# A change to a kernel

A Trainium2 kernel in raw Bass. Each change is traced through the code before it is run; then its result is given, and at the end why.

## The inputs

From the reference program:

~~~python
D_MODEL = 2048
BATCH = 1
SEQ = 256
DEPTH = 2
N_EVEN = (DEPTH + 1) // 2
N_ODD = DEPTH // 2
A_HEAD_DIM = 64
A_HEADS = D_MODEL // 128
A_KV_HEADS = A_HEADS // 8
A_WIDTH = A_HEADS * A_HEAD_DIM
A_KV_WIDTH = A_KV_HEADS * A_HEAD_DIM
WINDOW = 128
A_BLOCK = 128
ROPE_THETA = 10000.0
B_HEAD_DIM = 128
B_HEADS = (D_MODEL // 2) // B_HEAD_DIM
B_WIDTH = B_HEADS * B_HEAD_DIM
B_CHUNK = 16
LB_FLOOR = 1e-30
C_HEAD_DIM = 128
C_HEADS = D_MODEL // C_HEAD_DIM
C_WIDTH = C_HEADS * C_HEAD_DIM
C_BLOCK = 128
EVEN_SPLITS = [A_WIDTH, A_KV_WIDTH, A_KV_WIDTH, A_WIDTH, B_WIDTH, B_WIDTH, B_WIDTH, B_WIDTH]
EVEN_IN = sum(EVEN_SPLITS)
EVEN_MIX = A_WIDTH + B_WIDTH
ODD_IN = 4 * C_WIDTH
EPS = 1e-6
DEPTH_2 = 1
CHUNK = 64
MIX_WIDTH = D_MODEL
SSD_HEAD_DIM = 64
SSD_INNER = MIX_WIDTH // 2
SSD_HEADS = SSD_INNER // SSD_HEAD_DIM
SSD_GROUPS = 2
SSD_STATE = 128
SSD_CONV = 4
SSD_CONV_DIM = SSD_INNER + 2 * SSD_GROUPS * SSD_STATE
FOX_HEAD_DIM = 64
Q_BLOCK = 128
PEER_HEADS = 8
def setup_inputs(seed=0):
    out = dict(first_inputs(seed))
    for name, value in second_inputs(seed + 1).items():
        if name != "x":
            out[name + "_2"] = value
    return out
def setup_inputs(seed=0):
    import zlib
    import numpy as np
    out = dict(_drawn_inputs(seed))
    spreads = {}
    factors = {'q_norm_a': 8.0,
     'k_norm_a': 8.0,
     'sinks_a': 27.459,
     'g_norm_b': 3.469,
     'ln_odd': 2.881,
     'conv_b_2': 2.722,
     'ssd_norm_w_2': 18.788,
     'ln2_w_2': 16.911,
     'lnf_w_2': 7.884,
     'ln1_w_2': 4.268}
    for name, (base, spread) in spreads.items():
        noise = np.random.default_rng([zlib.crc32(name.encode()), seed]).standard_normal(out[name].shape)
        drawn = base * np.exp(spread * noise) if base else spread * noise
        out[name] = __import__('jax').numpy.asarray(drawn.astype(out[name].dtype))
    for name, factor in factors.items():
        out[name] = (out[name] * factor).astype(out[name].dtype)
    return out
~~~

## The kernel

This version passes the check below. Parts that the changes do not touch are left out, as marked.

~~~python
from contextlib import ExitStack
import numpy as np
import concourse.bass as bass
from concourse import mybir
F32 = mybir.dt.float32
F32R = mybir.dt.float32r
U32 = mybir.dt.uint32
BF16 = mybir.dt.bfloat16
ALU = mybir.AluOpType
ACT = mybir.ActivationFunctionType
AX = mybir.AxisListType
P = 128
T = 256
MT = T // P
# ... lines 15 to 23 left out
S_HEADS, S_HD, S_STATE = 16, 64, 128
F_HEADS, F_HD = 16, 64
LEVELS = 7
# ... lines 27 to 40 left out
V_LN = 0
# ... lines 42 to 51 left out
    for phase, rs in (
        ("even_in", [("w_in_even", 0, 512, 2, "tok", 0), ("w_in_even", 1024, 256, 1, "tok", 2),
                     ("w_in_even", 1280, 512, 4, "silu", 3), ("w_in_even", 3328, 512, 2, "chan", 7),
                     ("w_in_even", 4352, 512, 2, "tok", 9), ("w_in_even", 5376, 512, 2, "silu", 11)]),
        ("even_out", [("w_out_even", 0, 512, 4, "res", 0)]),
        ("odd_in", [("w_in_odd", 0, 512, 4, "scaled", 0), ("w_in_odd", 2048, 512, 4, "chan", 4),
# ... lines 58 to 66 left out
        for w, c0, width, n, kind, dest in rs:
# ... lines 68 to 76 left out
NORMED = ("even_in", "odd_in", "two_in", "peer_q")
PHASES = ["even_in", "even_out", "odd_in", "odd_out", "two_in", "two_out", "peer_q"]
def last_tile(phase):
    return max(r["base"] + r["n"] for r in RUNS if r["phase"] == phase) - 1
# ... lines 81 to 85 left out
    whole = t == first_tile(r["phase"]) or t in (last_tile("even_in") - 1, last_tile("even_in"), last_tile("two_in"))
    return r["kind"] in ("chan", "silu", "scaled", "eighth") and not whole
HALVED = [halved(r, i) for r in RUNS for i in range(r["n"])]
PAIR = [0]
for _t in range(N_TILES):
    PAIR.append(PAIR[_t] if HALVED[_t] else 1 - PAIR[_t])
NORM_AT = [8 * first_tile(phase) for phase in NORMED]
# ... lines 93 to 97 left out
TWO_TILE = last_tile("odd_out") + 1
ODD_TILE = last_tile("even_out") + 1
OUT_TILE = first_tile("even_out")
# ... lines 101 to 106 stand in the diff
G_TURN = 8 * TWO_TILE + 29
F_GATE = 8 * TWO_TILE + 31
F_FIRST = 8 * TWO_TILE + 47
# ... lines 110 to 115 stand in the diff
SCORES_OUT_AT = 8 * (Q_TILE + 1) + 6
TOP_FIRST = 8 * (Q_TILE + 1) + 7
# ... lines 118 to 123 left out
def step_at(place, first, every, steps):
    k, r = divmod(place - first, every)
    return k if r == 0 and 0 <= k < steps else None
def over_tiles(eng, phase, body):
    for r in [r for r in RUNS if r["phase"] == phase]:
        for i in range(r["n"]):
            body(r, i, PAIR[r["base"] + i], i == 0)
# ... lines 131 to 133 left out
    def link(self, ins):
        self.n += 1
        ins.then_inc(self.sem, 1)
        self.eng.wait_ge(self.sem, self.n)
def two_blocks(nc, a, out):
    ctx = ExitStack()
    with ctx:
# ... lines 141 to 144 left out
        with ExitStack() as layers:
            def layer_sb(name, shape, dt=F32):
                return layers.enter_context(nc.sbuf_tensor(name, shape, dt))
            HX = layer_sb("HX", [P, 2, KT, T], F32R)
            HH, HL = HX[:, 0, :, :], HX[:, 1, :, :]
            WH = layer_sb("WH", [P, 8, NW], F32R)
            RAW = layer_sb("RAW", [P, 4, 2048])
            WL = layer_sb("WL", [P, 8, NW], F32R)
# ... lines 153 to 155 left out
        with ExitStack() as rounded:
# ... lines 157 to 163 left out
            ROWS = rounded_sb("ROWS", 3 * T)
            rounded_sb("BEFORE_LFL0", 2944 - 3 * T, F32)
            LFL0 = rounded_sb("LFL0", P)
            NEG_R = rounded_sb("NEG_R", P)
            rounded_sb("BEFORE_ONES_R", 640, F32)
            ONES_R = rounded_sb("ONES_R", P)
            ID_R = rounded_sb("ID_R", P)
            LFL1 = rounded_sb("LFL1", P)
        BIG = sb("BIG", [P, 16, 1024])
        WORK = sb("WORK", [P, 4096])
        RDIAG = sb("RDIAG", [P, MT, P])
        YB = sb("YB", [P, 2, T])
        ID = sb("ID", [P, P])
        LE = sb("LE", [P, P])
        GT = sb("GT", [P, P])
        ONES = sb("ONES", [P, P])
# ... lines 180 to 183 left out
        COLS = sb("COLS", [P, V_COLS])
        ROPE = sb("ROPE", [P, 2, MT, 32])
        BC = sb("BC", [P, 208])
        SM = sb("SM", [P, 160])
        DTF = sb("DTF", [P, 2, MT, 16])
        BX = sb("BX", [P, 256])
        AMB = sb("AMB", [P, 512])
        RS = sb("RS", [P, T])
        banks = ctx.enter_context(nc.psum_tensor("bank", [P, 8 * 512], F32))
        bank = [banks[:, 512 * i:512 * (i + 1)] for i in range(8)]
# ... lines 194 to 210 left out
        DSK = SM[:, 0:8]
        bq, bf, bi, bg = BIG[:, 5:7, :], BIG[:, 7:9, :], BIG[:, 9:11, :], BIG[:, 11:13, :]
        even_spare = BIG[:, 13:16, :].rearrange("p a b -> p (a b)")
        MS = even_spare[:, 0:LEVELS * P].rearrange("p (l i) -> p l i", l=LEVELS)
# ... lines 215 to 229 left out
        S_SQ = [BIG[:, 7, :], BIG[:, 8, :]]
        S_RS = [WORK[:, 3456:3712], WORK[:, 3824:4080]]
        ROW_HEAD = [ROWS[:, 0:T], ROWS[:, T:2 * T]]
        ROW_ALL = ROWS[:, 2 * T:3 * T]
        F_COLS, S_COLS = AMB[:, 0:96], AMB[:, 96:192]
        S_BIAS = AMB[:, 192:240]
# ... lines 236 to 246 left out
        S_AEX, S_DT, F_TMP, S_TMP = WORK[:, 3712:3728], WORK[:, 3728:3760], WORK[:, 3760:3792], WORK[:, 3792:3824]
# ... lines 248 to 276 left out
        def _(sp):
            def load_tile(r, i, parity, first):
# ... lines 279 to 281 left out
                for j in range(4):
# ... lines 283 to 290 stand in the diff
                    else:
                        sp.dma_start(dst, src[:, k0:k0 + 4, c]).then_inc(s[f"w_full{j}"], 16)
            for m in range(MT):
# ... lines 294 to 324 left out
            pool.sem_inc(s["masks"], 1)
# ... lines 326 to 372 left out
            pool.sem_inc(s["masks"], 1)
# ... lines 374 to 464 left out
        def _(act):
# ... lines 466 to 471 left out
            def leave(r, i, parity, t):
                kind = r["kind"]
                if HALVED[t]:
                    half_low(r, i, t, 1)
                if kind in ("res", "chan", "scaled", "eighth"):
                    return
                if kind == "silu":
                    act.wait_ge(s["t_scaled"], r["silu"] + i + 1)
                    x = BIG[:, r["dest"] + i, :]
                    act.activation(x, x, ACT.Silu).then_inc(s["tile_free"], 1)
                    return
                act.wait_ge(s["ws_used"], 8 * (t + 1))
                if kind == "gate":
                    act.activation(GATES_T, bank[2 * parity][0:48, 0:T], ACT.Copy).then_inc(s["tile_free"], 1)
                    return
                if kind != "plain":
                    act.wait_ge(s["n_rstd"], NORMED.index(r["phase"]) + 1)
                for b in range(2):
                    ps = bank[2 * parity + b]
                    rstd = SM[:, 20 + b:21 + b]
                    w = r["width"]
                    ins = act.activation(BIG[:, r["dest"] + i, b * 512:b * 512 + w], ps[:, 0:w], ACT.Copy,
                                         scale=rstd if kind == "tok" else 1.0)
                ins.then_inc(s["tile_free"], 1)
# ... lines 496 to 536 left out
            def split_ahead(t, sub):
                if sub % 2 == 0:
                    act.wait_ge(s[f"w_full{sub // 2}"], 16 * (t + 1))
                act.wait_ge(s["ws_used"], 8 * t + (sub - 3))
                raw = RAW[:, sub // 2, :].rearrange("p (k n) -> p k n", k=4)
                k0 = 2 * (sub % 2)
                act.activation(WH[:, 2 * sub:2 * sub + 2, :], raw[:, k0:k0 + 2, :], ACT.Copy).then_inc(s["wh_done"], 1)
            def phase(name):
                over_tiles(act, name, split)
                if name.endswith("out"):
                    pending.pop()
                elif name != "even_in":
                    leave(*pending.pop())
# ... lines 550 to 562 left out
            def xt_out(n, i):
                for g in (2 * i, 2 * i + 1):
                    act.wait_ge(s["n_t"], 8 * n + g + 1)
                    for kk in range(2):
                        kt = 2 * g + kk
                        act.activation(XT[:, kt, :], bank[4 + g % 4][:, kk * T:(kk + 1) * T], ACT.Copy,
                                       scale=COLS[:, V_LN + 16 * n + kt:V_LN + 16 * n + kt + 1])\
                            .then_inc(s["n_xt"], 1)
# ... lines 571 to 576 left out
                act.wait_ge(s["tile_free"], NORM_AT[n] // 8)
                square_chunk(n, 3)
            def norm_high(n, first=0):
                for g in range(first, 8):
                    act.wait_ge(s["n_t"], 8 * n + g + 1)
                    for kk in range(2):
                        kt = 2 * g + kk
                        act.activation(HH[:, kt, :], bank[4 + g % 4][:, kk * T:(kk + 1) * T], ACT.Copy,
                                       scale=COLS[:, V_LN + 16 * n + kt:V_LN + 16 * n + kt + 1])\
                            .then_inc(s["n_h"], 1)
            def heads_high(c):
                act.wait_ge(s["y_ready"], c + 4)
# ... lines 589 to 594 stand in the diff
            def y_high_four(kt, tile):
                act.wait_ge(s["y_ready"], 8)
                act.wait_ge(s["ws_used"], 8 * OUT_TILE)
                act.activation(HH[:, kt:kt + 4, :], tile.rearrange("p (b t) -> p b t", t=T), ACT.Copy)\
# ... lines 599 to 602 left out
            def a_copy(g):
                act.wait_ge(s["qk_t"], g + 1)
                dst = qT[:, 2 * g:2 * g + 2, :] if g < 4 else kT[:, :, :]
# ... lines 606 to 657 left out
                    act.wait_ge(s["tile_free"], 8 + c)
# ... lines 659 to 691 left out
            def scores_out(i):
                for m in range(MT):
                    act.wait_ge(s["q_s"], 2 * i + m + 1)
                    act.activation(SC[:, m, i * NW:(i + 1) * NW], bank[2 * PAIR[Q_TILE + i] + m], ACT.Copy,
                                   scale=SM[:, 20 + m:21 + m])\
                        .then_inc(s["q_sc"], 1)
# ... lines 698 to 716 stand in the diff
                        .then_inc(s["y_h"], 4)
            def odd_high(g):
                act.wait_ge(s["ws_used"], 8 * ODD_OUT)
                act.wait_ge(s["y_ready"], 16 + 4 * (g + 1))
# ... lines 721 to 727 stand in the diff
                    odd_high(3)
                if place == A_PREPARE:
                    act.wait_ge(s["masks"], 2)
# ... lines 731 to 742 left out
                i = step_at(place, B_GATES, 4, 6)
                if i is not None:
                    gates_step(i)
# ... lines 746 to 763 stand in the diff
                        act.wait_ge(s["r_row"], n + 1)
                        act.activation(RS[:, :], bank[4][:, 0:T], ACT.Copy).then_inc(s["r_set"], 1)
                i = step_at(place, C_FIRST + C_ACT_LAG, 3, C_STEPS)
# ... lines 767 to 879 left out
            for sub in range(3):
                split_ahead(ODD_OUT, sub)
            odd_high(0)
# ... lines 883 to 905 stand in the diff
            def gate_exp(m, i, pairs):
                act.wait_ge(s["tk_e"], 4 * m + i + pairs)
                cols = GATE[:, m * PICKS + 32 * i:m * PICKS + 32 * (i + pairs)]
                act.activation(cols, cols, ACT.Exp).then_inc(s["tk_g"], pairs)
# ... lines 910 to 951 left out
        def _(dve):
            ch = Chain(dve, s["dve_chain"])
            link = ch.link
            pending = []
            def leave_half(r, i, t, half):
                dve.wait_ge(s["r_set"], NORMED.index(r["phase"]) + 1)
                dve.wait_ge(s["low_out"], 2 * sum(HALVED[:t]) + half + 1)
                dst = half_dst(r, i, half)
                link(dve.tensor_tensor(dst, half_sums(t, half, 0), dst, ALU.add))
                rs = RS[:, :].unsqueeze(1).broadcast_to([P, 2, T])
                if r["kind"] in ("chan", "silu"):
                    ins = dve.tensor_tensor(dst, dst, rs, ALU.mult)
                else:
# ... lines 965 to 971 stand in the diff
                if r["kind"] in ("chan", "silu", "scaled", "eighth"):
                    dve.wait_ge(s["r_set"], NORMED.index(r["phase"]) + 1)
                    dve.wait_ge(s["ws_used"], 8 * (t + 1))
                    rs = RS[:, :].unsqueeze(1).broadcast_to([P, 2, T])
                    for b in range(2):
                        dst = BIG[:, r["dest"] + i, b * 512:(b + 1) * 512].rearrange("p (c t) -> p c t", c=2)
                        ps = bank[2 * parity + b].rearrange("p (c t) -> p c t", c=2)
                        if r["kind"] in ("chan", "silu"):
                            ins = dve.tensor_tensor(dst, ps, rs, ALU.mult)
                        else:
                            by = float(C_HD if r["kind"] == "scaled" else F_HD) ** -0.5
                            ins = dve.scalar_tensor_tensor(dst, ps, by, rs, ALU.mult, ALU.mult)
                    ins.then_inc(s["t_scaled" if r["kind"] == "silu" else "tile_free"], 1)
# ... lines 985 to 991 stand in the diff
                ins.then_inc(s["tile_free"], 1)
            def split(r, i, parity, first):
                t = r["base"] + i
                w = r["width"]
# ... lines 996 to 1002 stand in the diff
                    if sub < AHEAD.get(t, 0):
# ... lines 1004 to 1010 left out
                    k0 = 2 * (sub % 2)
                    sl = 2 * (sub % 4)
                    dve.tensor_tensor(WL[:, sl:sl + 2, 0:w], raw[:, k0:k0 + 2, 0:w],
# ... lines 1014 to 1019 stand in the diff
                dve.wait_ge(s["wh_done"], 8 * t + sub + 1)
                raw = RAW[:, sub // 2, :].rearrange("p (k n) -> p k n", k=4)
                k0 = 2 * (sub % 2)
                dve.tensor_tensor(WL[:, 2 * sub:2 * sub + 2, :], raw[:, k0:k0 + 2, :],
                                  WH[:, 2 * sub:2 * sub + 2, :].bitcast(F32), ALU.subtract).then_inc(s["wl_done"], 1)
            def phase(name):
                over_tiles(dve, name, split)
                if not name.endswith("out") and name != "even_in":
                    leave(*pending.pop())
# ... lines 1029 to 1063 left out
            def y_low_eight(c, kt, tiles):
                dve.wait_ge(s["y_h"], c + 8)
                dve.tensor_tensor(HL[:, kt:kt + 8, :], tiles.rearrange("p a (b t) -> p (a b) t", t=T),
                                  HH[:, kt:kt + 8, :].bitcast(F32), ALU.subtract).then_inc(s["y_l"], 8)
                dve.wait_ge(s["y_l"], c + 8)
# ... lines 1069 to 1080 left out
                    dve.wait_ge(s["tile_free"], 3)
# ... lines 1082 to 1232 left out
                dve.wait_ge(s["tile_free"], ODD_TILE + 13 + g)
                dve.wait_ge(s["c_out"], 4 * (g + 1))
                dve.tensor_tensor(BIG[:, g, :], BIG[:, g, :], BIG[:, 12 + g, :], ALU.mult).then_inc(s["y_ready"], 4)
# ... lines 1236 to 1244 left out
                dve.tensor_tensor(lo, bank[5][32:48, 0:T], lo.bitcast(F32), ALU.subtract).then_inc(s["r_lo"], 1)
# ... lines 1246 to 1316 left out
            def group_low(c, g):
                dve.wait_ge(s["y_h"], c + 4 * (g + 1))
                dve.tensor_tensor(HL[:, 4 * g:4 * g + 4, :], BIG[:, g, :].rearrange("p (b t) -> p b t", t=T),
                                  HH[:, 4 * g:4 * g + 4, :].bitcast(F32), ALU.subtract).then_inc(s["y_l"], 4)
            def ssd_scale(g):
                dve.wait_ge(s["s_rs"], g + 1)
                for j in range(4 * g, 4 * g + 4):
# ... lines 1324 to 1329 stand in the diff
                if place == 8 * ODD_OUT + 4:
# ... lines 1331 to 1344 stand in the diff
                    decays_low(1)
                step = step_at(place, TOP_FIRST, 2, TOP_INSIDE)
                if step is not None:
# ... lines 1348 to 1409 left out
                    dve.wait_ge(s["tile_free"], TWO_TILE + 8 + k // 4)
# ... lines 1411 to 1442 left out
                dve.tensor_tensor(chan(11, h), y, chan(11, h), ALU.mult).then_inc(s["y_ready"], 1)
# ... lines 1444 to 1467 left out
            for sub in range(3):
                split_ahead(ODD_OUT, sub)
            leave(*pending.pop())
# ... lines 1471 to 1518 stand in the diff
                dve.wait_ge(s["tk_g"], 4 * m + i + pairs)
# ... lines 1520 to 1592 left out
        def _(pe):
            def mm(dst, lhsT, rhs, start, stop):
# ... lines 1595 to 1604 stand in the diff
                        pe.wait_ge(s["half_left"], sum(HALVED[:t]))
                    elif sub == 0 and t >= 2:
                        pe.wait_ge(s["tile_free"], t - 1)
                    if sub == 4 and HALVED[t]:
                        pe.wait_ge(s["tile_free"], t)
# ... lines 1610 to 1627 left out
                    for kk in range(2):
                        kt = 2 * sub + kk
                        sl = 2 * (sub % 4) + kk
                        last = kt == KT - 1
                        if toks:
# ... lines 1633 to 1654 stand in the diff
                    if g >= 4 and n == 0:
                        pe.wait_ge(s["n_l"], 2 * (g - 3))
                    elif g >= 4:
                        pe.wait_ge(s["n_xt"], 12 * (n - 1) + 2 * (g - 3))
                    for kk in range(2):
                        for m in range(MT):
                            c0 = (2 * g + kk) * P
# ... lines 1662 to 1664 left out
            def phase(name):
                over_tiles(pe, name, tile)
                if not name.endswith("out") and name != "even_in":
                    pe.wait_ge(s["tile_free"], last_tile(name) + 1)
# ... lines 1669 to 1726 left out
                    pe.wait_ge(s["tile_free"], TWO_TILE + 5)
# ... lines 1728 to 1734 left out
                    pe.wait_ge(s["tile_free"], TWO_TILE + 6 + h // 8)
# ... lines 1736 to 1745 left out
                        pe.wait_ge(s["tile_free"], ODD_TILE + 8)
# ... lines 1747 to 1761 left out
                        pe.wait_ge(s["tile_free"], ODD_TILE + 9 + h // 4)
# ... lines 1763 to 1774 left out
            def level_sums(u):
# ... lines 1776 to 1788 left out
                dst = bank[1].rearrange("p (a b) -> p a b", b=256) if m else bank[1] if u else bank[3]
                mm(dst, LFT[:, m, :], ends, True, False)
                mm(dst, LFL[m], ends, False, True).then_inc(s["b_es"], 1)
            def square_sums(h):
# ... lines 1793 to 1795 left out
                mm(bank[5 + 2 * (h % 2)][:, T:2 * T], ONES[:, :], BSQ, True, True).then_inc(s["b_ss"], 1)
# ... lines 1797 to 1804 stand in the diff
                pe.wait_ge(s["k_in"], 32)
# ... lines 1806 to 1809 left out
            def scores(i):
                pe.wait_ge(s["k_c"], 4)
                pe.wait_ge(s["tile_free"], Q_TILE + i + 1)
                for m in range(MT):
                    ps = bank[2 * PAIR[Q_TILE + i] + m]
                    for j in range(4):
                        f = 4 * i + j
                        ins = mm(ps[:, j * P:(j + 1) * P], chan(0, f)[:, m * P:(m + 1) * P], keys_t[:, f, :], True, True)
# ... lines 1818 to 1825 stand in the diff
                        pe.wait_ge(s["tile_free"], NORM_AT[n] // 8)
                        norm_t(n, (6, 7))
                for n in range(3):
                    if place == RS_AT[n]:
                        pe.wait_ge(s["masks"], 2)
# ... lines 1831 to 1841 left out
                    square_sums(B_HEADS - 1)
# ... lines 1843 to 1850 stand in the diff
                if i is not None:
                    scores(i)
                i = step_at(place, C_FIRST, 3, C_STEPS)
# ... lines 1854 to 1879 left out
                    pe.wait_ge(s["tile_free"], TWO_TILE + 3)
# ... lines 1881 to 1941 left out
                    values(i - 1)
# ... lines 1943 to 1991 stand in the diff
            for k, n in enumerate(ON_PE):
# ... lines 1993 to 2027 left out
~~~

## The check

Each version is built for the chip and then run in the instruction-level simulator with its race detector on. The run must end, and the outputs must be finite and agree with the reference within bounds. A version can fail by a data race, a semaphore race, a deadlock, NaN or inf, wrong values, a read of memory that it has not written, or a refusal by the build. The simulator fills memory that was never written with NaN and refuses most reads of bytes that still belong to an earlier tile.

## Change 1, to the kernel above

~~~diff
--- before.py
+++ after.py
@@ -101,6 +101,10 @@
 ODD_OUT = first_tile("odd_out")
 TWO_OUT = first_tile("two_out")
 AHEAD = {OUT_TILE: 4, ODD_OUT: 3, TWO_OUT: 4}
+TURN_AT = {n: tuple(NORM_AT[n] - 21 + 8 * i for i in range(3)) for n in (1, 2)}
+TURN_AT[3] = (8 * (TWO_OUT + 2) + 2, 8 * (TWO_OUT + 2) + 6, 8 * (TWO_OUT + 3) + 3)
+SQUARE_AT = {n: tuple(NORM_AT[n] - 18 + 8 * j for j in range(3)) for n in (1, 2)}
+SQUARE_AT[3] = (8 * (TWO_OUT + 2) + 3, 8 * (TWO_OUT + 2) + 7, 8 * (TWO_OUT + 3) + 6)
 C_FIRST = 8 * ODD_TILE + 70
 C_STEPS = C_HEADS + 3
 C_ACT_LAG, C_DVE_LAG = 2, 3
@@ -110,6 +114,8 @@
 S_GATE = 8 * TWO_TILE + 70
 S_CONV = 8 * TWO_TILE + 78
 S_ROWS = 8 * TWO_TILE + 90
+S_TURN, S_CB_AT = 8 * TWO_TILE + 91, 8 * TWO_TILE + 94
+SSD_LAG = 2
 Q_TILE = last_tile("two_out") + 1
 KEYS_AT = 8 * (Q_TILE + 1)
 SCORES_AT = 8 * (Q_TILE + 1) + 1
@@ -283,8 +289,12 @@
                     if r["base"] > 0 or not first:
                         sp.wait_ge(s["wl_done"], 8 * (t - 1) + (4 + j + 1 if HALVED[t - 1] else 2 * (j + 1)))
                     dst = RAW[:, j, :].rearrange("p (k n) -> p k n", k=4)[:, :, 0:r["width"]]
-                    c = bass.ds(r["c0"] + i * r["width"], r["width"])
-                    k0 = 4 * ((j + 2) % 4) if r["phase"] == "two_out" else 4 * j
+                    k0, col = 4 * j, i
+                    if t == TWO_OUT - 1:
+                        k0 = 4 * ((j + 2) % 4)
+                    elif t in (TWO_OUT, TWO_OUT + 1):
+                        k0, col = 4 * (j % 2) + (8 if t == TWO_OUT else 0), j // 2
+                    c = bass.ds(r["c0"] + col * r["width"], r["width"])
                     if r["kind"] == "gate":
                         sp.dma_start(dst[:, :, 0:32], src[:, 4 * j:4 * j + 4, 2560:2592]).then_inc(s[f"w_gate{j}"], 16)
                         sp.dma_start(dst[:, :, 32:48], src[:, 4 * j:4 * j + 4, 5648:5664]).then_inc(s[f"w_full{j}"], 16)
@@ -589,6 +599,7 @@
                 act.activation(HH[:, c:c + 4, :], BIG[:, 9 + c // 4, :].rearrange("p (b t) -> p b t", t=T), ACT.Copy)\
                     .then_inc(s["y_h"], 4)
             def y_high_eight(c, kt, tiles):
+                act.wait_ge(s["ws_used"], 8 * (TWO_OUT - 1) + 4)
                 act.wait_ge(s["y_ready"], c + 8)
                 act.activation(HH[:, kt:kt + 8, :], tiles.rearrange("p a (b t) -> p (a b) t", t=T), ACT.Copy)\
                     .then_inc(s["y_h"], 8)
@@ -698,19 +709,36 @@
             def group_squares(g):
                 act.wait_ge(s["s_yg"], 4 * (g + 1))
                 act.activation(S_SQ[g], BIG[:, g, :], ACT.Square).then_inc(s["s_sq"], 1)
-            def ssd_tail(place):
-                if place == 8 * TWO_OUT:
+            s_e = WORK[:, 768:1536].rearrange("p (b c) -> p b c", b=2)
+            def ssd_exp(h):
+                act.wait_ge(s["s_seg"], h + 1)
+                if h >= 2:
+                    act.wait_ge(s["s_l"], h - 1)
+                for c in range(3):
+                    ins = act.activation(s_e[:, h % 2, c * P:(c + 1) * P], bank[4 + h % 2][:, c * P:(c + 1) * P], ACT.Exp,
+                                         bias=S_BIAS[:, 16 * c + h:16 * c + h + 1])
+                ins.then_inc(s["s_ex"], 1)
+            def ssd_beside(place):
+                k = step_at(place, 8 * TWO_OUT + 4, 1, 4)
+                if k is not None:
+                    if k == 0:
+                        act.wait_ge(s["r_hi"], 2)
+                    for h in range(4 * k, 4 * k + 4):
+                        ssd_exp(h)
+                        if h == 13:
+                            group_squares(0)
+                if place == 8 * (TWO_OUT + 1):
+                    group_squares(1)
                     fetch_ln()
-                    group_squares(1)
-                if place == 8 * TWO_OUT + 3:
+                if place == 8 * (TWO_OUT + 1) + 1:
                     for g in range(2):
                         act.wait_ge(s["s_ss"], g + 1)
-                        act.activation(S_RS[g], bank[6 + g][:, 0:T], ACT.Ln, bias=SM[:, 22:23], scale=1.0 / 512)\
+                        act.activation(S_RS[g], bank[6 + g][:, T:2 * T], ACT.Ln, bias=SM[:, 22:23], scale=1.0 / 512)\
                             .then_inc(s["s_lnrs"], 1)
                     for g in range(2):
                         act.wait_ge(s["s_lnrs"], g + 1)
                         act.activation(S_RS[g], S_RS[g], ACT.Exp, scale=-0.5).then_inc(s["s_rs"], 1)
-                g = step_at(place, 8 * TWO_OUT + 5, 1, 2)
+                g = step_at(place, 8 * (TWO_OUT + 1) + 2, 1, 2)
                 if g is not None:
                     act.wait_ge(s["y_ready"], 44 + 4 * g)
                     act.activation(HH[:, 4 * g:4 * g + 4, :], BIG[:, g, :].rearrange("p (b t) -> p b t", t=T), ACT.Copy)\
@@ -721,7 +749,7 @@
                 act.activation(HH[:, 4 * g:4 * g + 4, :], BIG[:, g, :].rearrange("p (b t) -> p b t", t=T), ACT.Copy)\
                     .then_inc(s["y_h"], 4)
             def beside(place):
-                ssd_tail(place)
+                ssd_beside(place)
                 if place == 8 * ODD_OUT + 4:
                     odd_high(2)
                 if place == 8 * ODD_OUT + 5:
@@ -746,18 +774,16 @@
                 if place == NORM_AT[0] + 3:
                     rms(0, big_scratch)
                 for n, phase_ in ((1, "even_out"), (2, "odd_out"), (3, "two_out")):
-                    i = step_at(place, NORM_AT[n] - 17, 8, 3)
-                    if i is not None:
-                        xt_out(n, i)
+                    if place - 4 in TURN_AT[n]:
+                        xt_out(n, TURN_AT[n].index(place - 4))
                     if place == NORM_AT[n] + 3:
                         norm_parts(n)
                     if place == NORM_AT[n] + 4:
                         fetch_ln()
                         rms_end(n)
-                    t0 = last_tile(phase_) - 3
-                    j = step_at(place, 8 * (t0 + 1) + 6, 8, 3)
-                    if j is not None:
-                        act.wait_ge(s["tile_free"], t0 + j + 1)
+                    if place in SQUARE_AT[n]:
+                        j = SQUARE_AT[n].index(place)
+                        act.wait_ge(s["tile_free"], last_tile(phase_) - 2 + j)
                         square_chunk(n, j)
                 for n in range(3):
                     if place == RS_AT[n] + 2:
@@ -883,23 +909,10 @@
             odd_high(1)
             leave(*pending.pop())
             phase("odd_out")
-            phase("two_in")
-            sE = WORK[:, 768:1536].rearrange("p (b c) -> p b c", b=2)
-            act.wait_ge(s["r_hi"], 2)
-            for h in range(S_HEADS):
-                if h == 1:
-                    y_high_eight(32, 8, BIG[:, 5:7, :])
-                if h == 12:
-                    group_squares(0)
-                act.wait_ge(s["s_seg"], h + 1)
-                if h >= 2:
-                    act.wait_ge(s["s_l"], h - 1)
-                for c in range(3):
-                    ins = act.activation(sE[:, h % 2, c * P:(c + 1) * P], bank[4 + h % 2][:, c * P:(c + 1) * P], ACT.Exp,
-                                         bias=S_BIAS[:, 16 * c + h:16 * c + h + 1])
-                ins.then_inc(s["s_ex"], 1)
-                if h % 3 == 2 and h < 12:
-                    split_ahead(TWO_OUT, h // 3)
+            over_tiles(act, "two_in", split)
+            y_high_eight(32, 8, BIG[:, 5:7, :])
+            for sub in range(4):
+                split_ahead(TWO_OUT, sub)
             phase("two_out")
             phase("peer_q")
             scores_out(3)
@@ -965,7 +978,7 @@
                     by = float(C_HD if r["kind"] == "scaled" else F_HD) ** -0.5
                     ins = dve.scalar_tensor_tensor(dst, dst, by, rs, ALU.mult, ALU.mult)
                 ins.then_inc(s["half_left" if half == 0 else "t_scaled" if r["kind"] == "silu" else "tile_free"], 1)
-            def leave(r, i, parity, t):
+            def leave(r, i, parity, t, used=None):
                 if HALVED[t]:
                     leave_half(r, i, t, 1)
                     return
@@ -985,7 +998,7 @@
                     return
                 if r["kind"] != "res":
                     return
-                dve.wait_ge(s["ws_used"], 8 * (t + 1))
+                dve.wait_ge(s["ws_used"], used or 8 * (t + 1))
                 for m in range(MT):
                     x = XR[:, m, bass.ds(r["c0"] + i * NW, NW)]
                     ins = dve.tensor_tensor(x, x, bank[2 * parity + m][:, :], ALU.add)
@@ -996,7 +1009,7 @@
                 for sub in range(8):
                     beside(8 * t + sub)
                     if sub == 4:
-                        if not first:
+                        if not first and t != TWO_OUT + 1:
                             leave(r, i - 1, PAIR[t - 1], t - 1)
                         elif pending:
                             leave(*pending.pop())
@@ -1014,6 +1027,8 @@
                                       WH[:, sl:sl + 2, 0:w].bitcast(F32), ALU.subtract).then_inc(s["wl_done"], 1)
                 if HALVED[t]:
                     leave_half(r, i, t, 0)
+                if t == TWO_OUT + 1:
+                    leave(r, 0, PAIR[TWO_OUT], TWO_OUT, used=8 * t + 4)
                 if isinstance(i, int) and i == r["n"] - 1:
                     pending.append((r, i, parity, t))
             def split_ahead(t, sub):
@@ -1324,6 +1339,63 @@
                     z = BIG[:, j // 4, (j % 4) * T:(j % 4 + 1) * T]
                     dve.scalar_tensor_tensor(z, z, COLS[:, V_SSDN + j:V_SSDN + j + 1], S_RS[g],
                                              ALU.mult, ALU.mult).then_inc(s["y_ready"], 1)
+            X_D = BIG[:, 14:16, :].rearrange("p a b -> p (a b)").rearrange("p (m h d) -> p m h d", m=2, h=16)
+            C_B = WORK[:, 2304:3072].rearrange("p (g c) -> p g c", g=2)
+            s_e = WORK[:, 768:1536].rearrange("p (b c) -> p b c", b=2)
+            s_l = WORK[:, 1536:2304].rearrange("p (b c) -> p b c", b=2)
+            Z_S = BIG[:, 0:2, :].rearrange("p a b -> p (a b)")
+            def ssd_inputs(g):
+                m, hh = g // 2, g % 2
+                dve.wait_ge(s["s_xt"], g + 1)
+                dve.tensor_tensor(X_D[:, m, 8 * hh:8 * hh + 8, :],
+                                  bank[4 + 3 * hh][:, :].rearrange("p (h d) -> p h d", h=8),
+                                  S_DT[:, 16 * m + 8 * hh:16 * m + 8 * hh + 8].unsqueeze(2).broadcast_to([P, 8, 64]),
+                                  ALU.mult).then_inc(s["s_xd"], 1)
+            def ssd_products(g):
+                dve.wait_ge(s["s_cb"], g + 1)
+                cb = bank[6 - g]
+                dve.tensor_tensor(C_B[:, g, 0:P], cb[:, 0:P], LE[:, :], ALU.mult)
+                dve.tensor_copy(C_B[:, g, P:256], cb[:, P:256])
+                dve.tensor_tensor(C_B[:, g, 256:384], cb[:, 256:384], LE[:, :], ALU.mult).then_inc(s["s_cbm"], 1)
+            def ssd_decay(h):
+                dve.wait_ge(s["s_ex"], h + 1)
+                if h >= 2:
+                    dve.wait_ge(s["s_y"], h - 1)
+                dve.tensor_tensor(s_l[:, h % 2, :], s_e[:, h % 2, :], C_B[:, h // 8, :], ALU.mult)\
+                    .then_inc(s["s_l"], 1)
+            def ssd_gate(j):
+                dve.wait_ge(s["s_y"], 2 * j + 2)
+                xs = XBC[:, j * T:(j + 1) * T]
+                link(dve.scalar_tensor_tensor(xs, xs, DSK[:, j:j + 1], bank[6 + j % 2][:, 0:T], ALU.mult, ALU.add))
+                z = Z_S[:, j * T:(j + 1) * T]
+                dve.tensor_tensor(z, z, xs, ALU.mult).then_inc(s["s_yg"], 1)
+            def ssd_beside(place):
+                g = step_at(place, S_TURN + 2, 1, 4)
+                if g is not None:
+                    ssd_inputs(g)
+                k = step_at(place, 8 * TWO_OUT + 4, 1, 4)
+                if k is not None:
+                    if k == 0:
+                        ssd_products(0)
+                        ssd_products(1)
+                        dve.wait_ge(s["s_cbm"], 2)
+                    for i in range(4 * k, 4 * k + 4):
+                        ssd_decay(i)
+                        if i == 4:
+                            dve.wait_ge(s["masks"], 2)
+                            dve.wait_ge(s["tile_free"], TWO_OUT)
+                        if i >= 4 and i % 2 == 0:
+                            ssd_gate((i - 4) // 2)
+                if place == 8 * (TWO_OUT + 1):
+                    ssd_gate(6)
+                    ssd_gate(7)
+                if place == 8 * (TWO_OUT + 1) + 1:
+                    ssd_scale(0)
+                if place == 8 * (TWO_OUT + 1) + 2:
+                    group_low(40, 0)
+                    ssd_scale(1)
+                if place == 8 * (TWO_OUT + 1) + 3:
+                    group_low(40, 1)
             def beside(place):
                 if place == 8 * ODD_OUT + 3:
                     c_gate(3)
@@ -1331,14 +1403,7 @@
                     group_low(16, 2)
                 if place == 8 * ODD_OUT + 5:
                     group_low(16, 3)
-                if place == 8 * TWO_OUT + 3:
-                    ssd_scale(0)
-                if place == 8 * TWO_OUT + 5:
-                    group_low(40, 0)
-                if place == 8 * TWO_OUT + 6:
-                    ssd_scale(1)
-                if place == 8 * TWO_OUT + 7:
-                    group_low(40, 1)
+                ssd_beside(place)
                 if place == B_LOW:
                     decays_low(0)
                 if place == B_LOW_1:
@@ -1471,48 +1536,12 @@
             group_low(16, 0)
             group_low(16, 1)
             phase("odd_out")
-            phase("two_in")
-            dve.wait_ge(s["tile_free"], last_tile("two_in") + 1)
-            DT = S_DT
-            XD = BIG[:, 14:16, :].rearrange("p a b -> p (a b)").rearrange("p (m h d) -> p m h d", m=2, h=16)
-            for g in range(4):
-                m, hh = g // 2, g % 2
-                dve.wait_ge(s["s_xt"], g + 1)
-                dve.tensor_tensor(XD[:, m, 8 * hh:8 * hh + 8, :],
-                                  bank[g % 2][:, :].rearrange("p (h d) -> p h d", h=8),
-                                  DT[:, 16 * m + 8 * hh:16 * m + 8 * hh + 8].unsqueeze(2).broadcast_to([P, 8, 64]),
-                                  ALU.mult).then_inc(s["s_xd"], 1)
-            CB = WORK[:, 2304:3072].rearrange("p (g c) -> p g c", g=2)
-            for g in range(2):
-                dve.wait_ge(s["s_cb"], g + 1)
-                dve.tensor_tensor(CB[:, g, 0:P], bank[2 + g][:, 0:P], LE[:, :], ALU.mult)
-                dve.tensor_copy(CB[:, g, P:256], bank[2 + g][:, P:256])
-                dve.tensor_tensor(CB[:, g, 256:384], bank[2 + g][:, 256:384], LE[:, :], ALU.mult)\
-                    .then_inc(s["s_cbm"], 1)
-            dve.wait_ge(s["s_cbm"], 2)
-            sE = WORK[:, 768:1536].rearrange("p (b c) -> p b c", b=2)
-            sL = WORK[:, 1536:2304].rearrange("p (b c) -> p b c", b=2)
-            ZS = BIG[:, 0:2, :].rearrange("p a b -> p (a b)")
-            dve.wait_ge(s["masks"], 2)
-            for i in range(S_HEADS + 2):
-                if i == 3:
-                    y_low_eight(32, 8, BIG[:, 5:7, :])
-                if i < S_HEADS:
-                    h = i
-                    dve.wait_ge(s["s_ex"], h + 1)
-                    if h >= 2:
-                        dve.wait_ge(s["s_y"], h - 1)
-                    dve.tensor_tensor(sL[:, h % 2, :], sE[:, h % 2, :], CB[:, h // 8, :], ALU.mult)\
-                        .then_inc(s["s_l"], 1)
-                if i >= 2 and i % 2 == 1:
-                    j = (i - 2) // 2
-                    dve.wait_ge(s["s_y"], 2 * j + 2)
-                    xs = XBC[:, j * T:(j + 1) * T]
-                    link(dve.scalar_tensor_tensor(xs, xs, DSK[:, j:j + 1], bank[j % 2][:, 0:T], ALU.mult, ALU.add))
-                    z = ZS[:, j * T:(j + 1) * T]
-                    dve.tensor_tensor(z, z, xs, ALU.mult).then_inc(s["s_yg"], 1)
-                if i % 3 == 2 and i < 12:
-                    split_ahead(TWO_OUT, i // 3)
+            over_tiles(dve, "two_in", split)
+            y_low_eight(32, 8, BIG[:, 5:7, :])
+            for sub in range(3):
+                split_ahead(TWO_OUT, sub)
+            leave(*pending.pop())
+            split_ahead(TWO_OUT, 3)
             phase("two_out")
             phase("peer_q")
             def gates(m, i, pairs):
@@ -1595,10 +1624,59 @@
                 return pe.matmul(dst, lhsT, rhs, start=start, stop=stop, skip_group_check=True)
             inputs = {"even_in": ("n_l", 0), "even_out": ("y_l", 0), "odd_in": ("n_l", 16), "odd_out": ("y_l", 16),
                       "two_in": ("n_l", 32), "two_out": ("y_l", 32), "peer_q": ("n_l", 48)}
+            def half_pair(t, sub, kk):
+                k = 2 * (sub % 4) + kk
+                out_pair = PAIR[TWO_OUT] if sub < 4 else 1 - PAIR[TWO_OUT]
+                hk = k + 8 if t == TWO_OUT else k
+                for m in range(MT):
+                    ms = slice(m * P, (m + 1) * P)
+                    dst = bank[2 * out_pair + m]
+                    mm(dst, HH[:, hk, ms], WH[:, k, :], hk == 8, False)
+                    mm(dst, HL[:, hk, ms], WH[:, k, :], False, False)
+                    ins = mm(dst, HH[:, hk, ms], WL[:, k, :], False, hk == 7)
+                return ins
+            def first_halves(t):
+                for q in range(16):
+                    sub, kk = q // 2, q % 2
+                    if q == 0:
+                        pe.wait_ge(s["tile_free"], t - 1)
+                    if q == 8:
+                        pe.wait_ge(s["tile_free"], t)
+                    if kk == 0:
+                        if sub < 4:
+                            pe.wait_ge(s["y_l"], 34 + 2 * sub)
+                        pe.wait_ge(s["wl_done"], 8 * t + sub + 1)
+                    ins = half_pair(t, sub, kk)
+                    if kk == 1:
+                        ins.then_inc(s["ws_used"], 1)
+                    if q == 0:
+                        pe.wait_ge(s["r_lo"], 2)
+                        pe.wait_ge(s["s_cbm"], 2)
+                    if q <= 8:
+                        ssd_step(2 * q)
+                        ssd_step(2 * q + 1)
+                    if q == 10:
+                        group_sums(0)
+                        group_sums(1)
+            def second_halves(t):
+                for sub in range(8):
+                    beside(8 * t + sub)
+                    if sub < 4:
+                        pe.wait_ge(s["y_l"], 42 + 2 * sub)
+                    pe.wait_ge(s["wl_done"], 8 * t + sub + 1)
+                    for kk in range(2):
+                        ins = half_pair(t, sub, kk)
+                    ins.then_inc(s["ws_used"], 1)
             def tile(r, i, parity, first):
                 t = r["base"] + i
                 w = r["width"]
                 toks = r["kind"] in ("tok", "res")
+                if t == TWO_OUT:
+                    first_halves(t)
+                    return
+                if t == TWO_OUT + 1:
+                    second_halves(t)
+                    return
                 for sub in range(8):
                     beside(8 * t + sub)
                     if sub == 0 and t >= 1 and HALVED[t - 1]:
@@ -1633,22 +1711,22 @@
                             for m in range(MT):
                                 ms = slice(m * P, (m + 1) * P)
                                 dst = bank[2 * parity + m][:, 0:w]
-                                k = (kt + 8) % 16 if r["phase"] == "two_out" else kt
-                                mm(dst, HH[:, k, ms], WH[:, sl, 0:w], kt == 0, False)
-                                mm(dst, HL[:, k, ms], WH[:, sl, 0:w], False, False)
-                                ins = mm(dst, HH[:, k, ms], WL[:, sl, 0:w], False, last)
+                                mm(dst, HH[:, kt, ms], WH[:, sl, 0:w], kt == 0, False)
+                                mm(dst, HL[:, kt, ms], WH[:, sl, 0:w], False, False)
+                                ins = mm(dst, HH[:, kt, ms], WL[:, sl, 0:w], False, last)
                         elif r["kind"] == "gate":
                             dst = bank[2 * parity][0:w, 0:T]
                             mm(dst, WH[:, sl, 0:w], HH[:, kt, :], kt == 0, False)
                             mm(dst, WH[:, sl, 0:w], HL[:, kt, :], False, False)
                             ins = mm(dst, WL[:, sl, 0:w], HH[:, kt, :], False, last)
                         else:
+                            k = (kt + 8) % 16 if t == TWO_OUT - 1 else kt
                             for c in range(4):
                                 cs = slice(c * P, (c + 1) * P)
                                 dst = bank[2 * parity + c // 2][:, (c % 2) * T:(c % 2 + 1) * T]
-                                mm(dst, WH[:, sl, cs], HH[:, kt, :], kt == 0 and c % 2 == 0, False)
-                                mm(dst, WH[:, sl, cs], HL[:, kt, :], False, False)
-                                ins = mm(dst, WL[:, sl, cs], HH[:, kt, :], False, last)
+                                mm(dst, WH[:, sl, cs], HH[:, k, :], kt == 0 and c % 2 == 0, False)
+                                mm(dst, WH[:, sl, cs], HL[:, k, :], False, False)
+                                ins = mm(dst, WL[:, sl, cs], HH[:, k, :], False, last)
                     ins.then_inc(s["ws_used"], 1)
             def norm_t(n, groups):
                 for g in groups:
@@ -1797,8 +1875,54 @@
             def group_sums(g):
                 pe.wait_ge(s["s_sq"], g + 1)
                 for j in range(4):
-                    ins = mm(bank[6 + g][:, 0:T], ONES[:, :], S_SQ[g][:, j * T:(j + 1) * T], j == 0, j == 3)
+                    ins = mm(bank[6 + g][:, T:2 * T], ONES[:, :], S_SQ[g][:, j * T:(j + 1) * T], j == 0, j == 3)
                 ins.then_inc(s["s_ss"], 1)
+            X_BC = BIG[:, 11:14, :].rearrange("p a b -> p (a b)")
+            X_D = BIG[:, 14:16, :].rearrange("p a b -> p (a b)").rearrange("p (m h d) -> p m h d", m=2, h=16)
+            s_l = WORK[:, 1536:2304].rearrange("p (b c) -> p b c", b=2)
+            def ssd_turn(g):
+                m, hh = g // 2, g % 2
+                if g == 0:
+                    pe.wait_ge(s["y_ready"], 40)
+                    pe.wait_ge(s["s_xbc"], 2)
+                if g >= 2:
+                    pe.wait_ge(s["s_xd"], g - 1)
+                for j in range(4):
+                    k = 4 * hh + j
+                    ins = pe.transpose(bank[4 + 3 * hh][:, j * P:(j + 1) * P],
+                                       X_BC[:, k * T + m * P:k * T + (m + 1) * P], ID[:, :])
+                ins.then_inc(s["s_xt"], 1)
+            def ssd_states():
+                pe.wait_ge(s["s_xbc"], 3)
+                pe.wait_ge(s["r_hi"], 2)
+                pe.wait_ge(s["r_lo"], 2)
+                for g in range(2):
+                    B, C = X_BC[:, (8 + g) * T:(9 + g) * T], X_BC[:, (10 + g) * T:(11 + g) * T]
+                    mm(bank[6 - g][:, 0:T], B[:, 0:P], C, True, True)
+                    mm(bank[6 - g][:, T:384], B[:, P:T], C[:, P:T], False, True).then_inc(s["s_cb"], 1)
+            def ssd_step(i):
+                if i < S_HEADS:
+                    h = i
+                    g = ROW_HEAD[h % 2]
+                    ps = bank[4 + h % 2]
+                    if h == 0:
+                        pe.wait_ge(s["s_xd"], 4)
+                    pe.wait_ge(s["s_ag"], h + 1)
+                    if h >= 2:
+                        pe.wait_ge(s["s_ex"], h - 1)
+                    mm(ps[:, 0:T], ONES_R[:, :], g, True, False)
+                    mm(ps[:, T:384], ONES_R[:, :], g[:, P:T], False, False)
+                    mm(ps[:, 0:P], ID_R[:, :], NEG_R[:, :], False, False)
+                    mm(ps[:, T:384], ID_R[:, :], NEG_R[:, :], False, True).then_inc(s["s_seg"], 1)
+                if i >= SSD_LAG:
+                    h = i - SSD_LAG
+                    j = h // 2
+                    pe.wait_ge(s["s_l"], h + 1)
+                    if j >= 2:
+                        pe.wait_ge(s["s_yg"], j - 1)
+                    o = bank[6 + j % 2][64 * (h % 2):64 * (h % 2) + 64, :]
+                    mm(o[:, 0:T], X_D[:, 0, h, :], s_l[:, h % 2, 0:T], True, False)
+                    mm(o[:, P:T], X_D[:, 1, h, :], s_l[:, h % 2, T:384], False, True).then_inc(s["s_y"], 1)
             keys = KEYS.rearrange("p (f d) -> p f d", f=16)
             keys_t = KEYS_T.rearrange("p (f d) -> p f d", f=16)
             def turn_keys():
@@ -1818,8 +1942,8 @@
                     ins.then_inc(s["q_s"], 1)
             def beside(place):
                 for n in range(1, 4):
-                    i = step_at(place, NORM_AT[n] - 21, 8, 3)
-                    if i is not None:
+                    if place in TURN_AT[n]:
+                        i = TURN_AT[n].index(place)
                         pe.wait_ge(s["tile_free"], NORM_AT[n] // 8 - 3 + i)
                         norm_t(n, (2 * i, 2 * i + 1))
                     if place == NORM_AT[n] + 1:
@@ -1843,8 +1967,11 @@
                 if place == B_LEVELS:
                     pe.wait_ge(s["tile_free"], OUT_TILE - 1)
                     level_sums(0)
-                if place == 8 * TWO_OUT + 1:
-                    group_sums(1)
+                if place in (S_TURN, S_TURN + 2):
+                    for hh in range(2):
+                        ssd_turn(2 * ((place - S_TURN) // 2) + hh)
+                if place == S_CB_AT:
+                    ssd_states()
                 if place == KEYS_AT:
                     turn_keys()
                 i = step_at(place, SCORES_AT, 8, 3)
@@ -1943,49 +2070,7 @@
             phase("even_out")
             phase("odd_in")
             phase("odd_out")
-            phase("two_in")
-            XBC = BIG[:, 11:14, :].rearrange("p a b -> p (a b)")
-            pe.wait_ge(s["s_xbc"], 3)
-            for g in range(4):
-                m, hh = g // 2, g % 2
-                if g >= 2:
-                    pe.wait_ge(s["s_xd"], g - 1)
-                for j in range(4):
-                    k = 4 * hh + j
-                    ins = pe.transpose(bank[g % 2][:, j * P:(j + 1) * P],
-                                       XBC[:, k * T + m * P:k * T + (m + 1) * P], ID[:, :])
-                ins.then_inc(s["s_xt"], 1)
-            for g in range(2):
-                B, C = XBC[:, (8 + g) * T:(9 + g) * T], XBC[:, (10 + g) * T:(11 + g) * T]
-                mm(bank[2 + g][:, 0:T], B[:, 0:P], C, True, True)
-                mm(bank[2 + g][:, T:384], B[:, P:T], C[:, P:T], False, True).then_inc(s["s_cb"], 1)
-            XD = BIG[:, 14:16, :].rearrange("p a b -> p (a b)").rearrange("p (m h d) -> p m h d", m=2, h=16)
-            sL = WORK[:, 1536:2304].rearrange("p (b c) -> p b c", b=2)
-            pe.wait_ge(s["s_xd"], 4)
-            pe.wait_ge(s["r_lo"], 2)
-            for i in range(S_HEADS + 1):
-                if i == 14:
-                    group_sums(0)
-                if i < S_HEADS:
-                    h = i
-                    g = ROW_HEAD[h % 2]
-                    ps = bank[4 + h % 2]
-                    pe.wait_ge(s["s_ag"], h + 1)
-                    if h >= 2:
-                        pe.wait_ge(s["s_ex"], h - 1)
-                    mm(ps[:, 0:T], ONES_R[:, :], g, True, False)
-                    mm(ps[:, T:384], ONES_R[:, :], g[:, P:T], False, False)
-                    mm(ps[:, 0:P], ID_R[:, :], NEG_R[:, :], False, False)
-                    mm(ps[:, T:384], ID_R[:, :], NEG_R[:, :], False, True).then_inc(s["s_seg"], 1)
-                if i >= 1:
-                    h = i - 1
-                    j = h // 2
-                    pe.wait_ge(s["s_l"], h + 1)
-                    if j >= 2:
-                        pe.wait_ge(s["s_yg"], j - 1)
-                    o = bank[j % 2][64 * (h % 2):64 * (h % 2) + 64, :]
-                    mm(o[:, 0:T], XD[:, 0, h, :], sL[:, h % 2, 0:T], True, False)
-                    mm(o[:, P:T], XD[:, 1, h, :], sL[:, h % 2, T:384], False, True).then_inc(s["s_y"], 1)
+            over_tiles(pe, "two_in", tile)
             phase("two_out")
             phase("peer_q")
             scores(3)
~~~

### Trace

1. The diff in order.
- Constants: `TURN_AT`, `SQUARE_AT`, `S_TURN`, `S_CB_AT`, `SSD_LAG = 2`.
- SP: weight row and column order for tiles TWO_OUT-1, TWO_OUT and TWO_OUT+1 (buffer RAW).
- ACT: `y_high_eight` gains a `ws_used` wait. `ssd_exp`, the squares and Ln/Exp move into `ssd_beside`, and Ln reads bank 6/7 columns T:2T.
- DVE: `leave(..., used)`, and the SSD inputs, products, decays and gates move beside tiles.
- PE: `half_pair`, `first_halves`, `second_halves`, `ssd_turn` (banks 4, 7), `ssd_states` (6, 5), `ssd_step` (seg 4/5, y 6/7), and `group_sums` in T:2T.
- Removed: the serial SSD blocks on three engines, and PE's `tile_free` wait at the end of two_in.

2. Do weights meet the right activations? For tile TWO_OUT-1, j=0 loads `k0 = 8` and PE uses `k = (kt + 8) % 16` = 8 at kt=0; j=3 loads 4..7 and PE uses k=4..7. The tok branch now uses plain kt, so this needs a channel kind. The new `tile_free, TWO_OUT` wait before the first gate fits a z tile, but the run list is left out. Tile TWO_OUT loads rows 8..11 and 12..15 of column 0, then the same rows of column 1. `half_pair` uses `hk = k + 8` into PAIR[TWO_OUT] for sub<4 and the other pair afterwards. Tile TWO_OUT+1 loads rows 0..7 likewise. Start is at hk 8 and stop at hk 7, each once per column. The operands match.

3. Is HH or HL overwritten early? `y_high_eight` writes HH 8:16 after `ws_used >= 8*(TWO_OUT-1)+4`. Those four subs read k=8..15, so the slots are free. HL 8:16 follows through `y_h >= 40`. HH 0:8 is written after `y_ready >= 44`, which follows `s_ss`, issued on PE after all of two_in. Closed by those waits.

4. Pair ownership. q=0 waits `tile_free >= t-1`, and q=8 waits `tile_free >= t`, before the last two_in tile's pair is written. DVE leaves that tile before `split_ahead(TWO_OUT, 3)`. ACT's finish for a silu tile must come from its split, which is left out. At tile TWO_OUT+1 DVE skips the sub-4 leave and ends with `used=8 * t + 4`: column 0 is complete after second-half sub 3. Tile TWO_OUT+2 waits `tile_free >= TWO_OUT+1`, which that leave gives.

5. The turn. S_TURN = 91 past TWO_TILE. PE writes g=0,1 to banks 4,7 at 91, after `y_ready >= 40` and `s_xbc >= 2`. At 93, g=2,3 wait `s_xd` 1 and 2. DVE makes these at places 93 and 94. Can DVE reach 94? Its split for sub 5 reuses slots 2,3, freed by PE's sub 1, so yes. g=3 is consumed at place 96, the first place of two_out if two_in has 12 tiles, which the columns 5664 = 11*512 + 32 support. `ssd_states` waits `s_xbc` 3, `r_hi` 2 and `r_lo` 2 before banks 6 and 5; the printed low read in bank 5 is covered by `r_lo`.

6. Bank reuse at ssd_step 0: bank 4/7 readers are closed by `s_xd >= 4`, and bank 5/6 readers by `s_cbm >= 2`. X_D, C_B and s_e lie in memory the attention used earlier; `y_ready` 40 precedes the turn, and `s_cb` carries `s_xbc` 3. Who writes S_DT before place 93 is in left-out gate lines.

7. Is there a cycle among PE, ACT and DVE?
- First trip: q=0 runs steps 0,1. DVE at 8*TWO_OUT+4 makes the products from `s_cb` 2, which needs no later PE work. Exp 0,1, decays 0,1; step 2 waits `s_l` 1 and `s_ex` 1. Decay 3 needs `s_y` 2, made by step 3, which needs `s_l` 2.
- Middle: decay 11 needs `s_y` 10, step 11 at q=5. That q needs wl_done 8t+3, split ahead. Step 10 has h=8, j=4 and needs `s_yg` 3, gate 2 at i=8.
- Last: decay 15 needs `s_y` 14, step 15 at q=7. q=8 needs wl_done 8t+5, split before place +5. Step 16 needs `s_yg` 6, gate 5 at i=14. Step 17 needs `s_l` 16. Nine q values cover steps 0..17, and 16+2 are needed.

8. The sums. `group_sums(1)` at q=10 waits `s_sq` 2, then `s_yg` 8: gates 6,7 at the next tile's first place. DVE first needs split sub 7, slots freed by ws_used 8t+4, already given at q=7. Gate 7 needs `s_y` 16, given at q=8. DVE's next two splits need q=9 and q=11, which follow q=8. No cycle.

9. Does `group_sums(0)` meet a reader of bank 6? It waits only `s_sq >= 1`, i.e. `s_yg >= 4`. `ssd_gate(6)` reads bank 6 columns 0:T, and no semaphore puts it before that matmul. Bytes differ: the sums go to `[:, T:2 * T]`. The start flag clears bits, not data, as the Trainium skill's PSUM page says. That page also calls simultaneous access to one bank and quadrant a collision, whatever the columns. When do they meet? Step 17 waits decay 15. DVE then runs one split and gate 6. PE runs step 17 and the q=9 and q=10 pairs, twelve 512-column matmuls, before the sums. Simultaneity is unlikely, but no order is guaranteed. `group_sums(1)` is ordered after gate 7.

10. Tail. Ln waits `s_ss`; `ssd_scale` waits `s_rs`; `group_low(40, g)` waits `y_h` 44 and 48; PE waits `y_l` 42 up to 48. Counts agree with 40 at entry.

11. Norm 3: PE turns at TWO_OUT+2 subs 2 and 6 and TWO_OUT+3 sub 3 wait `tile_free` TWO_OUT+1, +2, +3. DVE leaves at sub 4 of the following tile, needing only completed PE subs, so the third wait at sub 3 is met. ACT's `xt_out` comes four places later. n_xt 28 for g=5 comes at TWO_OUT+3 sub 2, before ACT's sub 3 split. The squares wait the same counts. For n=1,2 the places equal the old ones: N-21, N-17, N-18.

12. DVE chains: the gate links its in-place x write before the product, and C_B is followed by `s_cbm >= 2`. The decay waits `s_ex`, and its slot waits `s_y`. All new operands are legal: one PSUM input at most on each DVE instruction.

13. Weighing. Order, counts and data layout close. The riskiest new access is `group_sums(0)` in bank 6 beside gate 6's read: disjoint columns close it bytewise, and the twelve matmuls in between make a real collision unlikely, yet a bank-wide ordering check would refuse it. The forecast is a narrow pass, with a bank race as the alternative.

Verdict before the run: it passes the check (chance of passing: 59 in 100).

### Result

The version failed with a data race.

~~~text
PsumBankConflict: PSUM bank conflict (core 0): PE WRITE(bank) and the earlier DVE READ(bank) both use PSUM bank 6, partitions 0-31, and nothing orders them: the earlier instruction is DVE instruction #1107 and engine PE is only synchronized with DVE instructions through #1105.
Prior Instruction I-8525 : DVE TensorScalarPtr wait:S[s_y]>=14 out=[dt.float32@BIG_set+12800:[[16384, 128], [1, 256]]] in=[dt.float32@BIG_set+12800:[[16384, 128], [1, 256]], dt.float32@SM_set+6:[[160, 128], [1, 1]], dt.float32@bank_set+3072:[[4096, 128], [1, 256]]] op0=AluOpType.mult reverse0=False op1=AluOpType.add reverse1=False apply_transpose=False is_tensor_scalar_addr=False is_scalar_tensor_tensor=True is_tensor_tensor_scan=False negate_second_output=False  update:S[dve_chain]++1
Current Instruction I-18250 :  PE Matmult wait:S[s_sq]>=1 out=[dt.float32@bank_set+3328:[[4096, 128], [1, 256]]] in=[dt.float32@BIG_set+7168:[[16384, 128], [1, 256]], dt.float32@ONES_set:[[128, 128], [1, 128]]] start_tensor_calc=True stop_tensor_calc=False tile_size=(128, 128) tile_position=(0, 0) 
~~~

## Trying a fix

Step 9 of the trace found this: `group_sums(0)` at `q == 10` (I-18250) waits only `s_sq` 1, which carries `s_yg` 4, while `ssd_gate(6)`, DVE #1107, still reads bank 6. PE needs `s_yg` 7; disjoint columns do not help.

~~~diff
--- before.py
+++ after.py
@@ -1657,4 +1657,5 @@
                         ssd_step(2 * q + 1)
                     if q == 10:
+                        pe.wait_ge(s["s_yg"], 7)
                         group_sums(0)
                         group_sums(1)
~~~

The seventh `s_yg` increment follows gate 6's linked PSUM read, so the sums in bank 6 start after it. Bank 7 is already ordered, since `s_sq` 2 needs gate 7. No new cycle arises: gate 6 needs `s_y` 14 and a split freed at q=7, and `group_sums(1)` already waited for more at the same place. Gate 7's increment follows the counted ones on DVE. What remains is a fault in the tail or norm 3 that the stop hid. Chance of passing: 86 in 100.

The patched version passed the check.

The run confirms that a wait for `s_yg` 7 ahead of `group_sums(0)` removes the bank 6 conflict, and that no later fault stops this version; the patched version was not run on a chip. The patch cures the fault. It gives up only the freedom of the first sums to run beside gate 6: `ssd_step(16)`, earlier on PE, already waits for `s_yg` 6, so gates 4 and 5 were ordered before. `group_sums(1)`, the next call on PE, already needed `s_yg` 8 through `s_sq` 2, so bank 7 needs no mending.

## Why change 1 failed

The deciding rule, shown by the message and stated in the Trainium skill's PSUM page, goes by bank and quadrant, not bytes. Before the change the head outputs used `bank[j % 2]` and the sums `bank[6 + g]`, so separate banks protected them.

On a chip an overlap raises PSUM_COLLISION and can give the gate wrong data. Whether these two meet in time was not run, but nothing prevents it.

The trace in hindsight. Step 9 named the exact pair and found that "no semaphore puts it before that matmul". It then weighed the odds: "Simultaneity is unlikely, but no order is guaranteed". Step 13 went further, saying that disjoint columns close it bytewise and "a bank-wide ordering check would refuse it", yet forecast a pass. Its "Order, counts and data layout close" was false for order, as step 9 had already shown.

Two things were assumed: that a race needs likely overlap, and that the matmuls at q=9 and q=10 would leave gate 6 time to finish. Gate 6 also stands behind DVE's sub-7 split, which likely waits for ACT's `wh_done` in left-out lines, so no bound on the gap can be read from the code.

The check fails a version for a data race, and the PSUM rule that step 9 cited ignores columns. Together with `s_sq >= 1` reaching only gate 3, and the `s_yg` 6 of `ssd_step(16)` only gate 5, that settled the result before the run. The deciding counts in steps 7 and 8 hold, and the patched version, which adds one wait on gate 6, passed. Step 11 misplaced one count: `n_xt` 28 comes from `xt_out(3, 0)` at TWO_OUT+2 sub 6, while TWO_OUT+3 sub 2 brings 32. The earlier place leaves its conclusion standing.

To carry over. When accumulators move into a bank that another engine still reads in the same quadrants, require a semaphore path from the last such read to the new write; neither disjoint columns nor intervening matmuls supply that order.
